# A change to a kernel

A Trainium2 kernel in Tile. Each change is traced through the code before it is run; then its result is given, and at the end why.

## The inputs

From the reference program:

~~~python
D_MODEL = 1024
BATCH = 1
SEQ = 512
DEPTH = 1
N_HEADS_A = 8
HEAD_DIM = 64
WIDTH_A = N_HEADS_A * HEAD_DIM
KV_RANK = 128
IDX_HEADS = 8
IDX_DIM = 64
TOPK_MAX = 256
N_HEADS_B = 8
WIDTH_B = N_HEADS_B * HEAD_DIM
BLOCK_Q = 128
N_BUCKETS = 32
MAX_EXACT = N_BUCKETS // 2
MAX_DISTANCE = 128
ATTN_SCALE = HEAD_DIM ** -0.5
IDX_SCALE = (IDX_HEADS ** -0.5) * (IDX_DIM ** -0.5)
N_GROUPS = 4
EXPERTS_PER_GROUP = 8
N_EXPERTS = N_GROUPS * EXPERTS_PER_GROUP
D_EXPERT = 256
TOP_K_INNER = 2
PLE_DIM = 256
EPS = 1e-6
_COLS = [
    ("q_a", WIDTH_A),
    ("c_kv", KV_RANK),
    ("q_idx", IDX_HEADS * IDX_DIM),
    ("k_idx", IDX_DIM),
    ("w_idx", IDX_HEADS),
    ("qkv_b", 3 * WIDTH_B),
    ("gate_a", D_MODEL),
    ("gate_b", D_MODEL),
]
IN_COLS = sum(c for _, c in _COLS)
DEPTH_2 = 2
GRID_W = 64
CTX_LEN = 256
N_MIXERS = 3
ROPE_BASE = 10000.0
Q_BLOCK = 128
N_MOD = 6
MLA_HEADS = 8
MLA_NOPE = 128
MLA_ROPE = 64
MLA_V = 128
MLA_Q_RANK = 384
MLA_KV_RANK = 256
def setup_inputs(seed=0):
    out = dict(first_inputs(seed))
    for name, value in second_inputs(seed + 1).items():
        if name != "x":
            out[name + "_2"] = value
    return out
def setup_inputs(seed=0):
    import zlib
    import numpy as np
    out = dict(_drawn_inputs(seed))
    spreads = {}
    factors = {'kv_norm': 2.857,
     'b_r1': 8.0,
     'b_r2': 6.365,
     'ple_norm': 5.958,
     'ctx_2': 3.842,
     'norm1_w_2': 6.856,
     'norm2_w_2': 6.493,
     'mla_q_norm_w_2': 8.0,
     'mla_kv_norm_w_2': 8.0,
     'mla_qn_w_2': 8.0,
     'mla_qr_w_2': 8.0,
     'mla_kn_w_2': 8.0,
     'mla_kr_w_2': 8.0,
     'hg_o_norm_w_2': 8.0}
    for name, (base, spread) in spreads.items():
        noise = np.random.default_rng([zlib.crc32(name.encode()), seed]).standard_normal(out[name].shape)
        drawn = base * np.exp(spread * noise) if base else spread * noise
        out[name] = jnp.asarray(drawn.astype(out[name].dtype))
    for name, factor in factors.items():
        out[name] = (out[name] * factor).astype(out[name].dtype)
    return out
~~~

## The kernel

This version passes the check below. Parts that the changes do not touch are left out, as marked.

~~~python
import math
from contextlib import ExitStack
import numpy as np
import concourse.bass as bass
import concourse.tile as tile
from concourse import mybir
F32 = mybir.dt.float32
F32R = mybir.dt.float32r
BF = mybir.dt.bfloat16
I32 = mybir.dt.int32
U32 = mybir.dt.uint32
AF = mybir.ActivationFunctionType
# ... lines 13 to 17 left out
S = 512
SC = 256
NT = S + SC
# ... lines 21 to 87 left out
def open_wp(k, raw=3, side="left"):
    k.RB = raw
    k.wp_pool = k.pool(name="wp", bufs=1, side=side)
# ... lines 91 to 150 left out
def lin(k, wh, wl, kc, xh, xl, outs, first=True, last=True):
    nc = k.nc
    for c in range(kc):
        for ps, sl in outs:
            nc.tensor.matmul(ps, wh[:, c], xh[:, c, sl], start=first and c == 0, stop=False)
            nc.tensor.matmul(ps, wh[:, c], xl[:, c, sl], start=False, stop=False)
        for ps, sl in outs:
            nc.tensor.matmul(ps, wl[:, c], xh[:, c, sl], start=False, stop=last and c == kc - 1)
def rsqrt(k, pool, out, src, scale):
    m = pool.tile([128, 16], F32, name="rsm", tag="rsm")[:, :out.shape[-1]]
    k.nc.vector.tensor_scalar(m, src, scale, EPS, op0=ALU.mult, op1=ALU.add)
    return rsqrt_of(k, pool, out, m)
def rsqrt_of(k, pool, out, m):
    nc = k.nc
    t = pool.tile([128, 16], F32, name="rst", tag="rst")[:, :out.shape[-1]]
    nc.scalar.activation(t, m, AF.Ln)
    nc.scalar.activation(out, t, AF.Exp, scale=-0.5)
    nc.vector.tensor_mul(out=t, in0=out, in1=out)
    nc.vector.tensor_mul(out=t, in0=t, in1=m)
    nc.vector.tensor_scalar(t, t, -0.5, 1.5, op0=ALU.mult, op1=ALU.add)
    return nc.vector.tensor_mul(out=out, in0=out, in1=t)
def rstd_sum(k, pool, x, kc, n, tag="", bufs=2):
    ss = pool.tile([128, n], F32, name="ss" + tag, tag="ss")
    for c in range(kc):
        add_square(k, pool, ss, x[:, c], c == 0, tag=tag, bufs=bufs)
    return ss
def add_square(k, pool, ss, x, first, scale=1.0, tag="", bufs=2, eng=None):
    nc = k.nc
    eng = eng or nc.vector
    if first:
        nc.scalar.activation(ss, x, AF.Square, scale=scale)
    else:
        sq = pool.tile([128, x.shape[-1]], F32, name="sq" + tag, tag="sq", bufs=bufs)
        nc.scalar.activation(sq, x, AF.Square, scale=scale)
        eng.tensor_tensor(out=ss, in0=ss, in1=sq, op=ALU.add)
def rstd_bcast(k, pool, psp, x, kc, n, width, tag=""):
    nc = k.nc
    nt = n // 128
    ss = rstd_sum(k, pool, x, kc, n, tag)
    pt = psp.tile([128, 512], F32, name="pst" + tag, tag="b")
    for t in range(nt):
        nc.tensor.matmul(pt[:, 2 * t:2 * t + 2], ss[:, t * 128:(t + 1) * 128], k.ones[:, :2], start=True, stop=True)
    r = pool.tile([128, 16], F32, name="r" + tag, tag="r")
    rsqrt(k, pool, r[:, :2 * nt], pt[:, :2 * nt], 1.0 / width)
    return [bcast(k, psp, r[:, 2 * t0:], min(nt - t0, 4)) for t0 in range(0, nt, 4)]
def bcast(k, psp, r, nt):
    pb = psp.tile([128, 512], F32, name="psb", tag="b")
    for t in range(nt):
        k.nc.tensor.matmul(pb[:, t * 128:(t + 1) * 128], r[:, 2 * t:2 * t + 1].to_broadcast([128, 128]),
                           cst(k, "ident"), start=True, stop=True)
    return pb[:, :nt * 128]
def split_to(k, hi, lo, src):
    nc = k.nc
    nc.scalar.copy(out=hi, in_=src)
    nc.vector.tensor_sub(out=lo, in0=src, in1=hi.bitcast(F32))
def norm_gain(k, pool, psp, x, n, gname, hi, lo, keep=None, tag=""):
    nc = k.nc
    pbs = rstd_bcast(k, pool, psp, x, 8, n, float(D), tag)
    for c in range(8):
        t = keep[:, c] if keep is not None else pool.tile([128, n], F32, name="nt" + tag, tag="nt")
        o = 0
        for pb in pbs:
            w = pb.shape[-1]
            nc.vector.scalar_tensor_tensor(t[:, o:o + w], x[:, c, o:o + w], vec(k, gname, c), pb,
                                           op0=ALU.mult, op1=ALU.mult)
            o += w
        if hi is not None:
            split_to(k, hi[:, c], lo[:, c], t)
def attention(k, x):
    nc, tc, I = k.nc, k.tc, k.I
    full = slice(0, S)
    with k.pool(name="gt", bufs=1, side="right") as gp:
        GT = gp.tile([128, 16, S], F32, name="GT")
        with k.pool(name="at", bufs=1) as ap, k.pool(name="adr", bufs=1, space=DRAM) as dr:
            st = attn_proj(k, x, ap, dr, GT)
            op = k.pool(name="ao", bufs=1, side="right")
            ot = op.__enter__()
            oa, ob = ot.tile([128, 4, S], F32, name="oa"), ot.tile([128, 4, S], F32, name="ob")
            last = attn_heads(k, st, oa, ob)
        with ExitStack() as es:
# ... lines 231 to 236 stand in the diff
                split_to(k, obH[:, j], obL[:, j], ob[:, j])
            with tc.issue_after(last[0].ins), tc.issue_after(last[1].ins):
                for m in range(8):
                    nc.scalar.activation(GT[:, 2 * m:2 * m + 2], GT[:, 2 * m:2 * m + 2], AF.Sigmoid)
                log_exp_table(k)
            gs = wstream(k, I["wbr"], range(16), 4)
            for m in range(8):
                for i, (oH, oL) in enumerate(((oaH, oaL), (obH, obL))):
                    _, wh, wl = next(gs)
                    py = pp.tile([128, S], F32, name="py")
                    lin(k, wh, wl, 4, oH, oL, [(py, full)])
                    nc.vector.tensor_mul(out=GT[:, 2 * m + i], in0=py, in1=GT[:, 2 * m + i])
# ... lines 249 to 255 stand in the diff
                    cs = slice(c, c + 4)
                    lin(k, wh[:, cs], wl[:, cs], 4, mH[:, cs], mL[:, cs], [(po, full)], c == 0, c == 4)
                    if c == 0 and m:
                        k.router.add(x, m - 1)
                nc.vector.tensor_add(out=x[:, m], in0=po, in1=x[:, m])
            k.router.add(x, 7)
        op.__exit__(None, None, None)
class Router:
    SQ = 144
    def __init__(self, k, pool):
# ... lines 266 to 280 stand in the diff
        for t in range(4):
            ts = slice(t * 128, (t + 1) * 128)
            nc.tensor.matmul(self.pr[:, t * 36:t * 36 + 36], x[:, c, ts], self.w[:, c], start=c + t == 0, stop=False,
                             skip_group_check=True)
        for t in range(4) if c > 5 else ():
            ts = slice(t * 128, (t + 1) * 128)
            self.last = nc.tensor.matmul(self.pr[:, self.SQ + 2 * t:self.SQ + 2 * t + 2], self.ss[:, ts],
                                         self.k.ones[:, :2], start=False, stop=c + t == 10, skip_group_check=True)
class Banks:
    def __init__(self, ps, tag, bufs):
        self.ps, self.tag, self.bufs = ps, tag, bufs
    def tile(self, shape, dt, name, tag=None):
        return self.ps.tile([128, 512], F32, name="bk_" + self.tag, tag=self.tag, bufs=self.bufs)
def attn_proj(k, x, ap, dr, GT):
    nc, tc, I = k.nc, k.tc, k.I
    full = slice(0, S)
    T = lambda name, *sh: ap.tile([128, *sh], F32, name=name)
    ckvT, qaT, qbT, kbT, vb = T("ckvT", S), T("qaT", 4, S), T("qbT", 4, S), T("kbT", 4, S), T("vb", 4, 512)
    cn, wuk, wuv, wi = T("cn", 4, 128), T("wuk", 4, 128), T("wuv", 8, 64), T("wi", 4, 8)
    acc = [None] + [T(f"acc{t}", (t + 1) * 128) for t in range(1, 4)]
    scr = dr.tile([128, 8, 640], F32, name="scr")
    with ExitStack() as es:
        Q = lambda name, bufs=1, **kw: es.enter_context(k.pool(name=name, bufs=bufs, **kw))
        hp, ps = Q("hp"), Q("aps", space=PSUM)
        mm = Banks(ps, "mm", 3)
        bank = lambda: ps.tile([128, 512], F32, name="ps_w", tag="w", bufs=2)
        hH, hL = hp.tile([128, 8, S], F32R, name="hH"), hp.tile([128, 8, S], F32R, name="hL")
        kiT, qiT = hp.tile([128, S], F32, name="kiT"), hp.tile([128, 4, S], F32, name="qiT")
        with k.pool(name="np", bufs=2) as wk, k.pool(name="tp", bufs=2) as tp:
            rb = tp.tile([32, 8], F32, name="rb", bufs=1)
            nc.gpsimd.dma_start(out=rb, in_=I["rel_bias"])
            t5 = tp.tile([32, 640], F32, name="t5", bufs=1)
            nc.gpsimd.dma_start(out=t5, in_=I["t5"])
            for h in range(8):
                fb = tp.tile([128, 640], F32, name="fb")
                for o, w in ((0, 320), (320, 320)):
                    pb = bank()
                    nc.tensor.matmul(pb[:, :w], rb[:, h:h + 1].to_broadcast([32, 128]), t5[:, o:o + w],
                                     start=True, stop=True)
                    nc.vector.tensor_copy(out=fb[:, o:o + w], in_=pb[:, :w])
                nc.gpsimd.dma_start(out=scr[:, h], in_=fb)
            nc.gpsimd.dma_start(out=wuk, in_=I["wuk"])
            nc.gpsimd.dma_start(out=wuv, in_=I["wuv"])
            norm_gain(k, wk, mm, x, S, "attn_norm", hH, hL)
            ws = wstream(k, I["win"], range(35), 8)
            def proj(n):
                for _ in range(n):
                    m, wh, wl = next(ws)
                    p = mm.tile(None, None, None)
                    lin(k, wh, wl, 8, hH, hL, [(p, full)])
                    if m == 0:
                        wiT = wk.tile([8, S], F32, name="wiT", tag="sq")
                        nc.scalar.activation(wiT, p[:8], AF.Copy, scale=IDX_SCALE)
                        pw = bank()
                        for t in range(4):
                            nc.tensor.transpose(pw[:, t * 8:t * 8 + 8], wiT[:, t * 128:(t + 1) * 128],
                                                cst(k, "ident")[:8, :8])
                        nc.vector.tensor_copy(out=wi, in_=pw[:, :32].rearrange("p (a b) -> p a b", a=4))
                    elif m == 1:
                        nc.scalar.copy(out=kiT, in_=p)
                    elif m < 6:
                        nc.scalar.copy(out=qiT[:, m - 2], in_=p)
                    elif m == 6:
                        raw = wk.tile([128, 1, S], F32, name="craw", tag="sq")
                        nc.scalar.copy(out=raw[:, 0], in_=p)
                        pb, = rstd_bcast(k, wk, mm, raw, 1, S, 128.0, "c")
                        nc.vector.scalar_tensor_tensor(ckvT, raw[:, 0], vec(k, "kv_norm"), pb,
                                                       op0=ALU.mult, op1=ALU.mult)
                    elif m < 11:
                        nc.scalar.activation(qaT[:, m - 7], p, AF.Copy, scale=0.125)
                    elif m < 15:
                        nc.scalar.activation(qbT[:, m - 11], p, AF.Copy, scale=0.125)
                    elif m < 19:
                        nc.scalar.copy(out=kbT[:, m - 15], in_=p)
                    else:
                        nc.scalar.copy(out=GT[:, m - 19], in_=p)
            proj(6)
            for t in range(3, 0, -1):
                n = (t + 1) * 128
                for h in range(8):
# ... lines 361 to 373 left out
                for _ in range(16):
# ... lines 375 to 382 left out
            for half in range(2):
                pv = [bank(), bank()]
                raw = [k.wp.tile([128, k.RN], F32, tag="raw", name="raw", bufs=k.RB) for _ in range(2)]
# ... lines 386 to 401 left out
def attn_heads(k, st, oa, ob):
    nc, tc, I = k.nc, k.tc, k.I
# ... lines 404 to 407 left out
    with k.pool(name="awk", bufs=2) as wk, k.pool(name="ahp", bufs=1, space=PSUM) as ps:
# ... lines 409 to 443 left out
            nc.vector.reciprocal(sm, sm)
            for t in range(3, -1, -1):
                o = slice(TO[t], TO[t] + (t + 1) * 128)
                nc.gpsimd.tensor_scalar(lg[:, o], lg[:, o], sm[:, t:t + 1], 1.0, op0=ALU.mult, op1=ALU.mult)
            return lg, last
        def dsa2(h, lg, _):
            r0 = 64 * (h % 2)
            pT = wk.tile([128, W], F32, name="pT", bufs=1)
            for js in ((0,), (1, 3), (2,)):
                pt = bank()
                for j in js:
                    o = JO[j] - JO[js[0]]
                    for t in range(j, 4):
                        nc.tensor.transpose(pt[:, o + (t - j) * 128:o + (t - j + 1) * 128],
                                            lg[:, TO[t] + j * 128:TO[t] + (j + 1) * 128], ident)
                n = sum(512 - 128 * j for j in js)
                nc.vector.tensor_copy(out=pT[:, JO[js[0]]:JO[js[0]] + n], in_=pt[:, :n])
            px = bank()
            for j in range(4):
                nc.tensor.matmul(px[:, j * 128:], cn[:, j], pT[:, JO[j]:JO[j] + 512 - 128 * j], start=j == 0, stop=j == 3)
            oT = wk.tile([128, S], F32, name="oT", bufs=1)
            nc.scalar.copy(out=oT, in_=px)
            nc.tensor.matmul(px[r0:r0 + 64], wuv[:, h], oT, start=True, stop=True)
            nc.vector.tensor_copy(out=oa[r0:r0 + 64, h // 2], in_=px[r0:r0 + 64])
        BK = ((0, 512), (512, 512), (1024, 256))
        two = lambda a, o, d: bass.AP(tensor=a.tensor, offset=a[:, o:o + 1].offset, ap=[list(a.ap[0]), [d, 2], [1, 128]])
        zat = lambda pz, j, o, n: pz[(0, 1, 2, 1)[j]][:, JO[j] % 512 + o:JO[j] % 512 + o + n]
        def sb1(h):
            r0 = 64 * (h % 2)
            pz = []
            ab = wk.tile([128, W], F32, name="ab")
            sp = wk.tile([128, W], F32, name="sp")
            for (o, n), js in zip(BK, ((0,), (1, 3), (2,))):
                p = ps.tile([128, 512], F32, name="ps_z", tag="z", bufs=4)
                pz.append(p)
                for j in js:
                    nc.tensor.matmul(p[:, JO[j] - o:JO[j] - o + 512 - 128 * j],
                                     kbT[r0:r0 + 64, h // 2, j * 128:(j + 1) * 128], qbT[r0:r0 + 64, h // 2, j * 128:],
                                     start=j < 3, stop=True, skip_group_check=j == 3)
                nc.scalar.activation(ab[:, o:o + n], p[:, :n], AF.Abs)
            nc.scalar.activation(ab, ab, AF.Exp, scale=-1.0)
            nc.scalar.activation(ab, ab, AF.Ln, bias=1.0)
            for (o, n), p in zip(BK, pz):
                nc.vector.scalar_tensor_tensor(sp[:, o:o + n], p[:, :n], 0.0, ab[:, o:o + n], op0=ALU.max, op1=ALU.add)
            for o, d in ((0, 512), (896, 128)):
                nc.gpsimd.tensor_tensor(out=two(sp, o, d), in0=two(sp, o, d),
                                        in1=cst(k, "sbmask")[:, None, :].to_broadcast([128, 2, 128]), op=ALU.mult)
            return pz, sp
        def sb2(h, po, pz, sp):
            r0 = 64 * (h % 2)
            for j in range(3, -1, -1):
                for jj in range(3, j - 1, -1):
                    n = 512 - 128 * jj
                    nc.tensor.matmul(zat(pz, j, (jj - j) * 128, n), cst(k, "tri") if jj == j else k.nones,
                                     sp[:, JO[jj]:JO[jj] + n], start=False, stop=jj == j, skip_group_check=True)
            at = wk.tile([128, W], F32, name="at", tag="ab")
            neg = cst(k, "sbneg")
            for (o, n), p, d in zip(BK, pz, (None, 384, None)):
                if d is None:
                    nc.vector.tensor_add(out=p[:, :128], in0=p[:, :128], in1=neg)
                else:
                    nc.vector.tensor_add(out=two(p, 0, d), in0=two(p, 0, d),
                                         in1=neg[:, None, :].to_broadcast([128, 2, 128]))
                last = nc.scalar.activation(at[:, o:o + n], p[:, :n], AF.Exp)
            for j in range(3, -1, -1):
                nc.tensor.matmul(po[r0:r0 + 64, j * 128:], vb[:, j, h * 64:h * 64 + 64],
                                 at[:, JO[j]:JO[j] + 512 - 128 * j], start=j == 3, stop=j == 0, skip_group_check=True)
            return last
        d, s = [dsa1(0), dsa1(1)], sb1(0)
        for h in range(8):
            dsa2(h, *d[h])
            if h < 6:
                d.append(dsa1(h + 2))
            s_next = sb1(h + 1) if h < 7 else None
            if h % 2 == 0:
                po = ps.tile([128, 512], F32, name="ps_o", tag="o", bufs=1)
            last = sb2(h, po, *s)
            if h % 2:
                nc.scalar.copy(out=ob[:, h // 2], in_=po)
            s = s_next
# ... lines 524 to 529 stand in the diff
    ident = cst(k, "ident")
# ... lines 531 to 539 stand in the diff
        bank = lambda tag, bufs: ps.tile([128, 512], F32, name="mps_" + tag, tag=tag, bufs=bufs)
# ... lines 541 to 555 stand in the diff
        tokF, wS, rS = slot[:, 0], slot[:, 1], slot[:, 2]
        with k.pool(name="mr", bufs=1) as rp:
            f2 = lambda name, *sh: rp.tile([128, *sh], F32, name=name)
            hnt = [rp.tile([128, D], F32, name="hnt", bufs=4) for t in range(4)]
            nc.gpsimd.dma_start(out=br, in_=I["br"].partition_broadcast(128))
            nc.gpsimd.dma_start(out=iota, in_=I["iota"].partition_broadcast(128))
            rsqrt(k, rp, r, pr[:, Router.SQ:Router.SQ + 8], 1.0 / D)
            lg = f2("lg", 4, 36)
            for t in range(4):
                V.scalar_tensor_tensor(lg[:, t], pr[:, t * 36:t * 36 + 36], r[:, 2 * t:2 * t + 1], br,
                                       op0=ALU.mult, op1=ALU.add)
            bc = lambda a, n: a[:, :, None].to_broadcast([128, 4, n])
            row = lambda a, n: a[:, None, :].to_broadcast([128, 4, n])
            g4, e32 = lg[:, :, 0:4], lg[:, :, 4:36].rearrange("p t (g i) -> p t g i", g=4)
            def first_max(v, n, rank, name):
                mx, eq, fr, oh = f2(name + "m", 4), f2(name + "e", 4, n), f2(name + "f", 4), f2(name + "o", 4, n)
                V.reduce_max(mx, v, axis=AX.X)
                V.tensor_tensor(out=eq, in0=v, in1=bc(mx, n), op=ALU.is_equal)
                V.tensor_mul(out=eq, in0=eq, in1=row(rank, n))
                V.reduce_max(fr, eq, axis=AX.X)
                V.tensor_tensor(out=oh, in0=eq, in1=bc(fr, n), op=ALU.is_equal)
                return mx, oh
            gm, goh = first_max(g4, 4, cst(k, "rank4"), "g")
            ge = f2("ge", 4, 4)
            V.tensor_sub(out=ge, in0=g4, in1=bc(gm, 4))
            exp = nc.scalar.activation(ge, ge, AF.Exp)
            for t in range(4):
                h = hnt[t]
                for q in range(2):
                    pt = bank("t", 2)
                    for c in range(4):
                        with tc.issue_after(k.router.last.ins):
                            nc.tensor.transpose(pt[:, c * 128:(c + 1) * 128], x[:, 4 * q + c, t * 128:(t + 1) * 128],
                                                ident)
                    with tc.issue_after(exp.ins) if t > 1 else ExitStack():
                        nc.scalar.copy(out=h[:, q * 512:(q + 1) * 512], in_=pt)
                nc.sync.dma_start(out=hn[t * 128:(t + 1) * 128], in_=h)
            em = f2("em", 4, 4, 8)
            V.tensor_mul(out=em, in0=e32, in1=goh[:, :, :, None].to_broadcast([128, 4, 4, 8]))
            e8 = f2("e8", 4, 8)
            V.reduce_sum(e8, em.rearrange("p t g i -> p t i g"), axis=AX.X)
            v1, o1 = first_max(e8, 8, cst(k, "rank8"), "p")
            e8b = f2("e8b", 4, 8)
            V.scalar_tensor_tensor(e8b, o1, -3e38, e8, op0=ALU.mult, op1=ALU.add)
            v2, o2 = first_max(e8b, 8, cst(k, "rank8"), "q")
            A = f2("A", 2, 4, 32)
            for i, o in enumerate((o1, o2)):
                V.tensor_mul(out=A[:, i].rearrange("p t (g i) -> p t g i", g=4),
                             in0=goh[:, :, :, None].to_broadcast([128, 4, 4, 8]),
                             in1=o[:, :, None, :].to_broadcast([128, 4, 4, 8]))
            At = rp.tile([128, 4, 32], BF, name="At")
            V.tensor_add(out=At, in0=A[:, 0], in1=A[:, 1])
            pp = bank("t", 2)
            for t in range(4):
                for v in range(t + 1):
                    nc.tensor.matmul(pp[:, t * 32:t * 32 + 32], k.strib if v == t else k.onesb, At[:, v],
                                     start=v == 0, stop=v == t)
            Ai, w2 = f2("Ai", 2, 4, 2, 32), f2("w2", 2, 4, 2)
            At_, R = [rp.tile([128, 2, 4, w], F32R, name=n) for n, w in (("At_", 32), ("R", 128))]
            for i in range(2):
                V.tensor_mul(out=At_[:, i], in0=A[:, i], in1=cst(k, "tokid")[:, :, None].to_broadcast([128, 4, 32]))
            pos, tmp, pr_ = f2("pos", 4, 32), f2("tmp", 2, 4, 32), f2("pr_", 2, 4)
            V.tensor_copy(out=pos, in_=pp[:, :128].rearrange("p (a b) -> p a b", a=4))
            V.tensor_mul(out=tmp, in0=A, in1=pos[:, None].to_broadcast([128, 2, 4, 32]))
            V.reduce_sum(pr_, tmp, axis=AX.X)
            pk = bank("t", 2)
            for i in range(2):
                V.tensor_tensor(out=R[:, i].rearrange("p t (a b) -> p t a b", a=2),
                                in0=iota[:, None, None, :64].to_broadcast([128, 4, 2, 64]),
                                in1=pr_[:, i, :, None, None].to_broadcast([128, 4, 2, 64]), op=ALU.is_equal)
                for t in range(4):
                    nc.tensor.matmul(pk[:, :32], R[:, i, t], At_[:, i, t], start=i + t == 0, stop=i + t == 4)
            for j in range(2):
                V.tensor_copy(out=tokS[64 * j:64 * j + 64], in_=pk[64 * j:64 * j + 64, j:32:2])
            pg, ex, den = f2("pg", 4), f2("ex", 4), f2("den", 4)
            V.tensor_sub(out=ex, in0=v2, in1=v1)
            nc.scalar.activation(ex, ex, AF.Exp)
            V.reduce_sum(pg, ge, axis=AX.X)
            V.reciprocal(pg, pg)
            V.tensor_scalar(den, ex, 1.0, None, op0=ALU.add)
            V.reciprocal(den, den)
            V.tensor_mul(out=w2[:, 0, :, 0], in0=den, in1=pg)
            V.tensor_mul(out=w2[:, 1, :, 0], in0=w2[:, 0, :, 0], in1=ex)
            for i in range(2):
                nc.gpsimd.tensor_copy(out=w2[:, i, :, 1], in_=r[:, 0:8:2])
            pw = bank("t", 2)
            for i in range(2):
                V.tensor_mul(out=Ai[:, i], in0=A[:, i, :, None].to_broadcast([128, 4, 2, 32]),
                             in1=w2[:, i, :, :, None].to_broadcast([128, 4, 2, 32]))
                for t in range(4):
                    nc.tensor.matmul(pw[:, :64], R[:, i, t].bitcast(F32),
                                     Ai[:, i, t].rearrange("p a b -> p (a b)"), start=i + t == 0, stop=i + t == 4)
            ov, nov = f2("ov", 2, 4), f2("nov", 1)
            V.tensor_scalar(ov, pr_, float(CAP), None, op0=ALU.is_ge)
            V.reduce_sum(nov, ov, axis=AX.XY)
            pn = bank("t", 2)
            nc.tensor.matmul(pn[:, :1], k.ones, nov, start=True, stop=True)
            V.tensor_copy(out=novi, in_=pn[:, :1])
            pw = pw[:, :64].rearrange("p (a b) -> p a b", a=2)
            for j in range(2):
                h = slice(64 * j, 64 * j + 64)
                V.tensor_copy(out=slot[h, 0], in_=pk[h, j:32:2])
                V.tensor_copy(out=slot[h, 1:], in_=pw[h, :, j:32:2])
            wo = f2("wo", 2, 4)
            V.tensor_mul(out=wo, in0=w2[:, :, :, 0], in1=ov)
            for t in range(4):
                V.tensor_scalar(rest[:, t], A[:, 0, t], wo[:, 0, t:t + 1], None, op0=ALU.mult)
                V.scalar_tensor_tensor(rest[:, t], A[:, 1, t], wo[:, 1, t:t + 1], rest[:, t],
                                       op0=ALU.mult, op1=ALU.add)
        gp = P("mhg", 2)
        def gather(p):
            hg = gp.tile([128, D], F32, name="hg")
            d = nc.gpsimd.indirect_dma_start(out=hg, out_offset=None, in_=hn,
                                             in_offset=bass.IndirectOffsetOnAxis(ap=tokS[:, p:p + 1], axis=0))
# ... lines 670 to 676 stand in the diff
        def combine(yh, yl, at):
            for c in range(8):
                pc = bank("c", 2)
                nc.tensor.matmul(pc, yh[:, c * 128:(c + 1) * 128], at, start=True, stop=False)
                nc.tensor.matmul(pc, yl[:, c * 128:(c + 1) * 128], at, start=False, stop=True)
                V.tensor_add(out=x[:, c], in0=pc, in1=x[:, c])
        late = None
        for p in range(NE // 2):
            hg, _ = got[p] if p < 2 else gather(p)
            hT = sp.tile([128, 8, 128], F32, name="hT")
            for q in range(2):
                pt = bank("t", 2)
                for c in range(4):
                    nc.tensor.transpose(pt[:, c * 128:(c + 1) * 128], hg[:, (4 * q + c) * 128:(4 * q + c + 1) * 128],
                                        ident)
                V.tensor_mul(out=hT[:, 4 * q:4 * q + 4], in0=pt.rearrange("p (a b) -> p a b", a=4), in1=gain(q, 128))
            if p == 10:
                with tc.issue_after(silu.ins):
                    context(k, cp, bank, mod, cx)
            wg = [ahead[e] if e < len(ahead) else weights(e) for e in (2 * p, 2 * p + 1)]
            pu = bank("u", 1)
            for c in range(8):
                for j in range(2):
                    nc.tensor.matmul(pu[64 * j:64 * j + 64], hT[:, c, 64 * j:64 * j + 64], wg[j][0][:, c],
                                     start=c == 0, stop=c == 7)
            sg = sp.tile([128, 256], F32, name="sg")
            silu = nc.scalar.activation(sg, pu[:, :256], AF.Silu, scale=rS[:, p:p + 1])
            V.scalar_tensor_tensor(sg, pu[:, 256:], rS[:, p:p + 1], sg, op0=ALU.mult, op1=ALU.mult)
            if late:
                combine(*late)
            pt = bank("t", 2)
            for f_ in range(2):
                nc.tensor.transpose(pt[:, f_ * 128:(f_ + 1) * 128], sg[:, f_ * 128:(f_ + 1) * 128], ident)
            hd = sp.tile([128, 2, 128], F32, name="hd")
            V.tensor_copy(out=hd.rearrange("p a b -> p (a b)"), in_=pt[:, :256])
            yh, yl, at = [sp.tile([128, w_], F32R, name=n, tag=n + str(p % 2), bufs=1)
                          for n, w_ in (("yh", D), ("yl", D), ("at", S))]
            V.tensor_scalar(at, iota, tokF[:, p:p + 1], None, op0=ALU.is_equal)
            for q in range(2):
                py = bank("y", 2)
                for f_ in range(2):
                    for j in range(2):
                        nc.tensor.matmul(py[64 * j:64 * j + 64], hd[:, f_, 64 * j:64 * j + 64],
                                         wg[j][1][:, f_, q * 512:(q + 1) * 512], start=f_ == 0, stop=f_ == 1)
                h, l = yh[:, q * 512:(q + 1) * 512], yl[:, q * 512:(q + 1) * 512]
                nc.scalar.activation(h, py, AF.Copy, scale=wS[:, p:p + 1])
                V.scalar_tensor_tensor(l, py, wS[:, p:p + 1], h.bitcast(F32), op0=ALU.mult, op1=ALU.subtract)
            late = yh, yl, at
        combine(*late)
        k.silu = silu
class Stats:
    def __init__(self, k, pool, n, fast=False):
        self.k, self.pool, self.n, self.fast = k, pool, n, fast
        self.ss = pool.tile([128, n], F32, name=f"ss{n}")
        self.rb = pool.tile([128, n], F32, name=f"rb{n}")
        self.i, self.bank, self.pt = 0, None, None
    def add(self, x):
        i, self.i = self.i, (self.i + 1) % 8
        nc = self.k.nc
        sq = self.ss if i == 0 else self.pool.tile([128, S], F32, name="sqs", bufs=5 if self.fast else 2)[:, :self.n]
        self.last = nc.scalar.activation(sq, x, AF.Square)
        if i == 0:
            self.parts = [sq]
        elif i == 7 or i == 4 and self.fast:
            self.parts.append(sq)
        else:
            eng = nc.vector if i > 4 and self.fast else nc.gpsimd
            eng.tensor_tensor(out=self.parts[-1], in0=self.parts[-1], in1=sq, op=ALU.add)
        if self.bank and (i == 6 or i == 3 and self.fast):
            self.sums()
    def sums(self):
        nt, start, stop = self.n // 128, self.pt is None, self.i == 0 and len(self.parts) == 1
        if start:
            self.pt = self.tile()
        p = self.parts.pop(0)
        for t in range(nt):
            self.k.nc.tensor.matmul(self.pt[:, 2 * t:2 * t + 2], p[:, t * 128:(t + 1) * 128],
                                    self.k.ones[:, :2], start=start and t == 0, stop=stop and t == nt - 1)
    def finish(self, bank=None):
        k, nt = self.k, self.n // 128
# ... lines 757 to 763 left out
    def tile(self, *a, **kw):
        return self.bank()
# ... lines 766 to 777 left out
def context(k, pool, bank, mod, cx):
    nc = k.nc
    class B:
        def tile(self, *a, **kw):
            return bank("t", 2)
    nt = SC // 128
    ss = pool.tile([128, SC], F32, name="ssc")
    for j in range(8):
# ... lines 786 to 791 left out
        nc.scalar.activation(c if j else ss, c, AF.Square)
        if j:
            nc.gpsimd.tensor_tensor(out=ss, in0=ss, in1=c, op=ALU.add)
    split_to(k, cx.hi[:, :, SC:], cx.lo[:, :, SC:], mod[:, 0:8])
    pt = bank("t", 2)
    for t in range(nt):
        nc.tensor.matmul(pt[:, 2 * t:2 * t + 2], ss[:, t * 128:(t + 1) * 128], k.ones[:, :2],
# ... lines 799 to 803 left out
    nc, tc, I = k.nc, k.tc, k.I
# ... lines 805 to 850 left out
def ctx_products(k, cx, raw, rp, ps):
# ... lines 852 to 854 left out
    ss, sq, bias = raw[:, 6].rearrange("p (a b) -> p a b", a=3), raw[:, 7, :SC], raw[:, 7, SC:SC + 12]
    bias = bias.rearrange("p (a b) -> p a b", a=6)
    for m, p in mla_in(k, B, cx.hi, cx.lo):
# ... lines 858 to 860 left out
        for i, (o, n) in enumerate(GROUPS):
            if m == o:
                A.activation(ss[:, i], raw[:, m, CX], AF.Square)
            elif o < m < o + n:
                A.activation(sq, raw[:, m, CX], AF.Square)
                nc.gpsimd.tensor_tensor(out=ss[:, i], in0=ss[:, i], in1=sq, op=ALU.add)
    cx.r, mr = rp.tile([128, 16], F32, name="rcx"), rp.tile([128, 16], F32, name="mcx")
    pt = B.tile(None, None, None)
    for i, (o, n) in enumerate(GROUPS):
        for t in range(2):
            nc.tensor.matmul(pt[:, 4 * i + 2 * t:4 * i + 2 * t + 2], ss[:, i, t * 128:(t + 1) * 128], k.ones[:, :2],
# ... lines 872 to 878 left out
def ple(k, x, cx, mod, raw, rp, ps, Q):
    nc, tc, I = k.nc, k.tc, k.I
# ... lines 881 to 884 left out
    ap, wk, ep = Q("pla"), Q("plw", 2), Q("ple")
# ... lines 886 to 897 left out
    with k.pool(name="plh", bufs=1) as hp:
# ... lines 899 to 904 left out
        for m, wh, wl in wstream(k, I["wplg"], range(8), 8):
            pg, pq = mm.tile(None, None, None), mm.tile(None, None, None)
            lin(k, wh, wl, 8, hH, hL, [(pg, full)])
            _, wh, wl = next(ps_)
# ... lines 909 to 936 left out
def ada(k, bank, pool, layer):
    nc = k.nc
    mod = k.cp.tile([128, 48, 2], F32, name=f"mod{layer}")
    for g in range(12):
# ... lines 941 to 955 left out
        if g // 2 in (1, 4):
            gain = vec(k, ("n1", "n2")[g // 8] + f"_{layer}", 4 * (g % 2), 4)
# ... lines 958 to 974 left out
def ple_mla(k, x, cx, mod):
    nc, tc, I = k.nc, k.tc, k.I
    with ExitStack() as es:
        P = lambda name, bufs=1, **kw: es.enter_context(k.pool(name=name, bufs=bufs, **kw))
        rp = P("mlr", side="right")
# ... lines 980 to 982 left out
        lp = k.pool(name="mlc", bufs=1, side="right")
        with ExitStack() as e2:
            Q = lambda name, bufs=1, **kw: e2.enter_context(k.pool(name=name, bufs=bufs, **kw))
            ps = Q("mlp", space=PSUM, side="right")
# ... lines 987 to 1001 left out
        def prepared():
            lp.__exit__(None, None, None)
            o.append(P("mlo", side="right").tile([128, 2, 4, NT], F32R, name="o1"))
# ... lines 1005 to 1013 left out
        pp = P("mlq", 2, space=PSUM, side="right")
# ... lines 1015 to 1020 left out
        for (m, wh, wl), (_, parts) in zip(wstream(k, I["mwo"], [m for m, _ in order], 8), order):
# ... lines 1022 to 1045 left out
    nc, tc, I = k.nc, k.tc, k.I
# ... lines 1047 to 1083 left out
def mla_heads(k, lat, ps, hp_, wk, adp, out, prepared):
    nc, tc, I = k.nc, k.tc, k.I
# ... lines 1086 to 1091 left out
    def pair(hp):
# ... lines 1093 to 1098 left out
        T = lambda name, *sh: [hp_.tile([128, *sh], F32R, name=name + n) for n in "HL"]
        return qw, kw, T("qn", 2, NT), T("kn", 2, NT), hp_.tile([128, 2, NT], F32R, name="qr"), \
            hp_.tile([128, 6, 256], F32, name="vn")
    def prep1(pr, t, after=None):
# ... lines 1103 to 1184 left out
    def att2(pr, hp, i, t, st):
        vn = pr[5]
        _, sc, p, nk = st
# ... lines 1188 to 1202 left out
    for t in range(6):
        st.append(prep1(prs[0], t))
# ... lines 1205 to 1212 left out
    at = (0, 1, 3, 5, 7, 9)
    for hp in range(4):
        if hp < 3:
            prs.append(pair(hp + 1))
        for u, (i, t) in enumerate(units):
# ... lines 1218 to 1220 left out
            late.append((prs[hp], hp, i, t, s))
# ... lines 1222 to 1236 left out
def ffn(k, x, c, mod, w13, w2):
    nc, tc, I = k.nc, k.tc, k.I
# ... lines 1239 to 1241 left out
    with ExitStack() as es:
        P = lambda name, bufs=1, **kw: es.enter_context(k.pool(name=name, bufs=bufs, **kw))
        fp, pp = P("ffp"), P("ffq", 1, space=PSUM)
# ... lines 1245 to 1249 left out
        for half in range(2):
            g13 = wstream(k, w13, range(22 * half, 22 * half + 22), 8)
            for f in range(11):
                pg = []
                for tag in ("g", "u"):
                    with ExitStack() as e2:
                        for ins in k.stx.last if half == f == 0 and c is None else ():
                            e2.enter_context(tc.issue_after(ins.ins))
                        _, wh, wl = next(g13)
                    pg.append((wh, wl, [(bank(tag), full)] + ([(bank(tag + "c")[:, :SC], CX)] if c is not None else [])))
                if half == f == 0:
# ... lines 1261 to 1266 left out
                    wk = P("ffw", 2)
# ... lines 1268 to 1275 left out
                for (g, sl), (u, _) in zip(pg[0][2], pg[1][2]):
# ... lines 1277 to 1312 left out
def hgrn(k, x, c, mod):
    nc, tc, I = k.nc, k.tc, k.I
    V = nc.vector
    with ExitStack() as es:
        P = lambda name, bufs=1, **kw: es.enter_context(k.pool(name=name, bufs=bufs, **kw))
        op = P("hgo", side="right")
        oT = op.tile([128, 8, S], F32, name="oT")
        ap = P("hgv", side="right")
# ... lines 1321 to 1325 left out
        pp = P("hgp", 6, space=PSUM, side="right")
        k.stx.bank = lambda: pp.tile([128, 512], F32, name="st", bufs=2)
        pl = []
        for h in (6, 7):
# ... lines 1330 to 1335 left out
            for m in range(4 if h == 6 else 8):
                if m >= len(pl):
                    pl.append(pp.tile([128, 512], F32, name="pl"))
# ... lines 1339 to 1345 left out
def hgrn_heads(k, x, c, mod, Q, lb, oml, oT, ap):
    nc, tc, I = k.nc, k.tc, k.I
# ... lines 1348 to 1350 left out
    pa_ = k.pool(name="hga", bufs=1, side="right")
    p_ = pa_.__enter__()
    aH, aL = [p_.tile([128, 8, NT], F32R, name="a" + n) for n in "HL"]
    with k.pool(name="hgt", bufs=1, side="right") as np_, k.pool(name="hgq", bufs=1, space=PSUM) as pp:
# ... lines 1355 to 1390 left out
    wk = Q("hgk", 1)
    ws = wstream(k, I["hgw"], range(32), 8)
    T = lambda name, *sh, bufs=1: wk.tile([128, *sh], F32, name=name, bufs=bufs)
# ... lines 1394 to 1397 left out
    def gates(h):
        q, G = T("q", S, bufs=2), T("G", S, bufs=2)
        KK, EE, SG, TT = T("KK", 2, NT, bufs=2), T("EE", 2, NT, bufs=2), T("SG", 2, NT + 1), T("TT", 2, 6, bufs=2)
        _, wh, wl = next(ws)
# ... lines 1402 to 1404 left out
        _, wh, wl = next(ws)
# ... lines 1406 to 1410 left out
        for d in range(2):
            _, wh, wl = next(ws)
# ... lines 1413 to 1416 left out
            lt.append(pl)
# ... lines 1418 to 1449 left out
    def scan(h, q, G, KK, EE, TT, fill=None):
# ... lines 1451 to 1527 left out
        sq = T("sq", S)
        A.activation(sq, po, AF.Square)
        pn = bank("a", 3)
        nc.tensor.matmul(pn, k.ones, sq, start=True, stop=True)
        A.activation(sq, pn, AF.Ln, bias=k.eps, scale=1.0 / 128)
        A.activation(sq, sq, AF.Exp, scale=-0.5)
        V.scalar_tensor_tensor(oT[:, h], po, vec(k, "onorm"), sq, op0=ALU.mult, op1=ALU.mult)
        G_.tensor_tensor(out=oT[:, h], in0=oT[:, h], in1=G, op=ALU.mult)
    g, fill = gates(0), None
    for h in range(8):
        n = gates(h + 1) if h < 7 else None
        if h == 6:
            pa_.__exit__(None, None, None)
            pa_ = k.pool(name="hgx", bufs=1, side="right")
# ... lines 1542 to 1546 left out
    for _ in fill:
        pass
    return *late, lambda: pa_.__exit__(None, None, None)
def program(tc, I, out):
    nc = tc.nc
    k = K()
    with ExitStack() as es:
# ... lines 1554 to 1563 left out
        open_wp(k, 2, "right")
# ... lines 1565 to 1573 left out
def prep(inp):
# ... lines 1575 to 1589 left out
    A["wr"] = rows_P(np.concatenate([g["w_r1"][0], g["w_r2"][0].transpose(1, 0, 2).reshape(D, 32)], 1))
# ... lines 1591 to 1639 left out
    k.nc, k.tc, k.I = nc, tc, I
# ... lines 1641 to 1673 left out
    I = {n: nc.dram_tensor("in_" + n, a.shape, mybir.dt.from_np(a.dtype), kind="ExternalInput").ap()
         for n, a in arrays.items()}
# ... lines 1676 to 1681 left out
~~~

## The check

Each version is built for the chip and then run in the instruction-level simulator with its race detector on. The run must end, and the outputs must be finite and agree with the reference within bounds. A version can fail by a data race, a semaphore race, a deadlock, NaN or inf, wrong values, a read of memory that it has not written, or a refusal by the build. The simulator fills memory that was never written with NaN and refuses most reads of bytes that still belong to an earlier tile. Tile gives a tile its slot at its first write; tiles of one tag take their slots in the order in which the code first writes them, while other ready work may be reordered; a deadlock over slots is found when the kernel is built.

## Change 1, to the kernel above

~~~diff
--- before.py
+++ after.py
@@ -231,6 +231,7 @@
             Q = lambda name, bufs=1, **kw: es.enter_context(k.pool(name=name, bufs=bufs, **kw))
             mp, wk, pp = Q("mp"), Q("mwk", 3), Q("mpp", 3, space=PSUM)
             mH, mL = mp.tile([128, 8, S], F32R, name="mH"), mp.tile([128, 8, S], F32R, name="mL")
+            k.router = Router(k, mp)
             oaH, oaL, obH, obL = [mp.tile([128, 4, S], F32R, name=n) for n in ("oaH", "oaL", "obH", "obL")]
             for j in range(4):
                 split_to(k, oaH[:, j], oaL[:, j], oa[:, j])
@@ -249,7 +250,6 @@
                 mt = wk.tile([128, S], F32, name="mt")
                 nc.gpsimd.tensor_tensor(out=mt, in0=GT[:, 2 * m], in1=GT[:, 2 * m + 1], op=ALU.add)
                 split_to(k, mH[:, m], mL[:, m], mt)
-            k.router = Router(k, wk)
             for m, wh, wl in wstream(k, I["wout"], range(8), 8):
                 po = pp.tile([128, S], F32, name="po")
                 for c in (0, 4):
@@ -266,15 +266,16 @@
         self.k, self.pool = k, pool
         self.ps = k.pool(name="mpr", bufs=1, space=PSUM, side="right")
         self.pr = self.ps.__enter__().tile([128, 512], F32, name="pr")
-        self.w = pool.tile([128, 8, 36], F32, name="wr", bufs=1)
+        self.w = pool.tile([128, 8, 36], F32, name="wr")
+        self.sq = [pool.tile([128, S], F32, name="sqr", bufs=4) for _ in range(4)]
         k.nc.gpsimd.dma_start(out=self.w, in_=k.I["wr"])
         k.nc.gpsimd.tensor_tensor(out=self.w, in0=self.w, in1=vec(k, "ffn_norm", 0, 8)[:, :, None].to_broadcast(
             [128, 8, 36]), op=ALU.mult)
     def add(self, x, c):
         nc = self.k.nc
-        sq = self.pool.tile([128, S], F32, name="sqr", bufs=2)
+        sq = self.sq[c % 2]
         if c in (0, 7):
-            self.ss = sq = self.pool.tile([128, S], F32, name="ssr", bufs=2)
+            self.ss = sq = self.sq[2 + c % 2]
         nc.scalar.activation(sq, x[:, c], AF.Square)
         if sq is not self.ss:
             nc.gpsimd.tensor_tensor(out=self.ss, in0=self.ss, in1=sq, op=ALU.add)
@@ -524,6 +525,7 @@
     return d[7][1], last
 NE = 32
 CAP = 64
+PLACE = [1, 0, 2, 3, 4, 1, 0] + [3, 2, 1, 4] + [3, 0, 2, 1, 4] * 4 + [3]
 def moe(k, x, mod, cx):
     nc, tc, I = k.nc, k.tc, k.I
     V = nc.vector
@@ -531,9 +533,7 @@
     with ExitStack() as es:
         P = lambda name, bufs=1, **kw: es.enter_context(k.pool(name=name, bufs=bufs, **kw))
         mp = P("mo")
-        wps = [None] * 5
-        for i in (4, 2, 3, 0, 1):
-            wps[i] = P("mw%d" % i, side="right")
+        wps = [P("mw%d" % i, side="right") for i in range(5)]
         pr = k.router.pr
         es.push(k.router.ps)
         ps = P("mps", 1, space=PSUM)
@@ -541,15 +541,13 @@
         f = lambda name, *sh: mp.tile([128, *sh], F32, name=name)
         hn = k.dram.tile([S, D], F32, name="hn")
         def weights(e, q=nc.sync):
-            p = wps[e % 5]
+            p = wps[PLACE[e]]
             a = p.tile([128, 8, 512], F32, name="wgu")
             q.dma_start(out=a, in_=I["wgu"][e])
             b = p.tile([128, 2, D], F32, name="wdn")
             k.moe_end = q.dma_start(out=b, in_=I["wdn"][e])
             return a, b
-        ahead = [None] * 5
-        for e in (0, 2, 4, 1):
-            ahead[e] = weights(e)
+        ahead = [weights(e) for e in range(4)]
         r, br = f("r", 8), f("br", 36)
         rest, novi, iota = f("rest", 4, 32), mp.tile([128, 1], I32, name="novi"), f("iota", S)
         tokS, slot = mp.tile([128, NE // 2], I32, name="tokS"), f("slot", 3, NE // 2)
@@ -670,7 +668,7 @@
             return hg, d
         got = [gather(0), gather(1)]
         with tc.issue_after(got[1][1].ins):
-            ahead[3] = weights(3, nc.gpsimd)
+            ahead.append(weights(4, nc.gpsimd))
         moe_rest(k, x, hn, r, rest, novi, bank)
         sp, cp = P("msp", 2), P("mcx")
         gain = lambda q, n: vec(k, "ffn_norm", 4 * q, 4)[:, :, None].to_broadcast([128, 4, n])
~~~

### Trace

1. Hunks in order.
- `k.router = Router(k, mp)` now stands right after `mH`, `mL`. The later `Router(k, wk)` is gone.
- In `Router.__init__`, `wr` loses `bufs=1`, and four `sqr` tiles of [128, 512] F32 are made in the pool passed in (`bufs=4`).
- `add` takes `self.sq[c % 2]` for squares and `self.sq[2 + c % 2]` for the sum at c = 0 and 7, in place of fresh `sqr` and `ssr` tiles.
- `PLACE` is a new table, indexed by expert.
- Pools `mw0`..`mw4` (SBUF, right) open in numeric order rather than 4, 2, 3, 0, 1.
- `weights` uses `wps[PLACE[e]]`. `ahead` holds experts 0..3 from sync, and expert 4 is appended from the gpsimd queue.

2. Where does the Router's new pool live?
`mp` comes from `Q("mp")`, so `bufs=1` and it is entered on `es`. `k.router.add(x, 7)` is printed as the last line inside that `with ExitStack()` block, so `self.w` and `self.sq` are used only while `mp` is open. `moe` reads `k.router.pr` and `k.router.last`. The first is a PSUM tile of `mpr`, whose pool is closed by `es.push(k.router.ps)` in `moe`, not by attention's `es`. No SBUF tile of the Router is read after `mp` closes. `wr` without `bufs` inherits 1 from `mp`, the same count as before.

3. Space in attention.
Before, the Router took `wr` 8*36*4 = 1152 bytes, `sqr` 2 x 2048 and `ssr` 2 x 2048 in `wk`. After, it takes 1152 and 4 x 2048 in `mp`. Both pools are open together on the same stack, so the sum is equal and nothing grows.

4. PSUM with the Router created earlier.
`mp, wk, pp` are entered first, then `mpr` on the right, in both versions. -free: The `ahp` pool of `attn_heads` has closed before this block. `pr` is first written at `add(x, 0)`, so creation alone takes no slot.

5. What do the Router's moved gpsimd instructions meet?
`k.nc.gpsimd.dma_start(out=self.w, in_=k.I["wr"])` is followed by an in-place multiply of `self.w` by `vec(k, "ffn_norm", 0, 8)`. Both operands are SBUF, which GpSimd may use. The bytes may have belonged to `at` or `awk`, now closed, so the first write carries waits on their last accessors. Could that block attention's own gpsimd work, such as the `tensor_scalar` on `lg`? Those come earlier in program order, and they do not depend on the DMA. The `issue_after(last[...])` blocks cover only the sigmoids and `log_exp_table`, which come later on the Activation queue. No cycle forms. Does the multiply see landed data? It is a tracked read after write on `self.w`, and it waits for the DMA's completion semaphore.

6. `add` by hand.
- c = 0: `self.ss = sq = self.sq[2]`. Square goes into it. `sq is not self.ss` is false, so there is no add.
- c = 1: `sq = self.sq[1]`, square, then gpsimd adds it into `sq[2]`.
- c = 2: `self.sq[0]`, the same.
- c = 3: `self.sq[1]` again. The Activation write must follow the gpsimd read of c = 1. It is the same tile object, so the overlap is seen as a write after read and gets a wait.
- c = 6: `self.sq[0]` added into `sq[2]`, which now holds squares 0..6. The matmuls for t = 0..3 read `self.ss` = `sq[2]`.
- c = 7: 2 + 7 % 2 = 3, so `self.ss = self.sq[3]` holds only the square of chunk 7. The matmuls read that with `start=False`; `stop` comes at c + t = 10, thus t = 3.
The total is 0..6 plus 7, the intended sum. A wrong index such as 2 for c = 7 would still have been ordered, but it does not occur.

7. Slots of tag `sqr`.
The first writes come in the order sq[2], sq[1], sq[0], sq[3], while creation order is 0..3. Could an out-of-order first write starve? Four tiles share four slots, so no first write needs a release, and order is irrelevant. Every tile is written before it is read, since ACTIVATE Square fills all 512 columns.

8. `pr` bits.
The first Router matmul has `start` at c + t = 0. The Trainium skill (PSUM) says such a matmul clears the bank's bits over the quadrants written, and later ones without the flag overwrite where clear and add where set. Columns 0..143 and 144..151 are disjoint, and no flag changed.

9. Length and content of `PLACE`.
7 + 4 + 20 + 1 = 32, so indices 0..31 are valid. Expert to place:
0→1, 1→0, 2→2, 3→3, 4→4, 5→1, 6→0, 7→3, 8→2, 9→1, 10→4, 11→3, 12→0, 13→2, 14→1, 15→4, 16→3, 17→0, 18→2, 19→1, 20→4, ..., 30→4, 31→3.

10. Does some pair need one place twice?
Each place has one buffer for `wgu` and one for `wdn`, and both experts of a pair are read together in the `pu` matmuls. Pairs: (1,0), (2,3), (4,1), (0,3), (2,1), (4,3), (0,2), (1,4), (3,0), (2,1), (4,3), (0,2), (1,4), (3,0), (2,1), (4,3). All are distinct.

11. Does each reuse wait on an earlier pair only?
- p = 2: expert 5 on place 1 waits for expert 0, pair 0.
- p = 3: expert 6 waits for 1 (pair 0), expert 7 for 3 (pair 1).
- p = 4: 8 waits for 2, 9 for 5 (pair 2).
- p = 5: 10 waits for 4, 11 for 7 (pair 3).
- p = 6: 12 waits for 6, 13 for 8 (pair 4).
- p = 15: 30 waits for 25 (pair 12), 31 for 26 (pair 13).
Each load on sync waits only on finished-able pairs, so the queue cannot lock.

12. The list `ahead`.
It has experts 0..3 from `weights(e) for e in range(4)`, then `append(weights(4, nc.gpsimd))`, giving length 5. The append runs before `for p in range(NE // 2)`. In the loop `e < len(ahead)` picks 0..4, and index equals expert. At p = 2 expert 4 comes from `ahead`, expert 5 is loaded fresh.

13. Can the four early sync loads block the `hn` stores behind them?
Their first tiles in `mw0`..`mw3` may overlie the closed `gt` and `ao` regions or attention's `mp`. Those wait on attention's end, which does not depend on `hn`. Expert 4 rides the gpsimd queue behind the second gather, on a place never used before. The plain copy has equal dtypes, legal on that queue.

14. Pool order and space in `moe`.
Each `mw` pool is 16384 + 8192 = 24576 bytes in any order, so the total is the same. All sit on the right and `es` leaves in reverse. Concurrent pools never share bytes, so only which closed region each place overlies changes, and Tile orders that. `moe_rest` is left out; its call is unchanged and passes no weight pool.

15. Forecast.
No fault was met. The riskiest new access is the rewriting of `self.sq[c % 2]` by the Activation engine while gpsimd may still read it; it is the same persistent tile, so the wait on gpsimd reading `in1=sq` closes it. Next is `PLACE`, closed by the pair enumeration in step 10. The remaining doubt lies in unseen lines of `moe_rest` and the scheduler's slot handling. The version is expected to pass.

Verdict before the run: it passes the check (chance of passing: 92 in 100).

### Result

The version passed the check.

## Why change 1 passed

A near version deadlocked:

~~~text
DeadlockException: Deadlock detected!
Tile wgu_4781 (needed by I-4782, InstDMACopy from kernel.py::546) is waiting for a slot of tag 'wgu' (without tag= or offset=, a tile's tag is its name) of pool 'mw1' (bufs=1); all of that tag's slots are held by wgu_3977.
Tile wdn_4783 (needed by I-4784, InstDMACopy from kernel.py::548) is waiting for a slot of tag 'wdn' (without tag= or offset=, a tile's tag is its name) of pool 'mw1' (bufs=1); all of that tag's slots are held by wdn_3979.
[cut]
~~~

From that version to this one:

~~~diff
--- before.py
+++ after.py
@@ -268,5 +268,5 @@
         self.pr = self.ps.__enter__().tile([128, 512], F32, name="pr")
         self.w = pool.tile([128, 8, 36], F32, name="wr")
-        self.sq = [pool.tile([128, S], F32, name="sqr") for _ in range(4)]
+        self.sq = [pool.tile([128, S], F32, name="sqr", bufs=4) for _ in range(4)]
         k.nc.gpsimd.dma_start(out=self.w, in_=k.I["wr"])
         k.nc.gpsimd.tensor_tensor(out=self.w, in0=self.w, in1=vec(k, "ffn_norm", 0, 8)[:, :, None].to_broadcast(
~~~

The easiest place to break is the slot count of tag `sqr`. `Router(k, mp)` puts its tiles in `mp`, whose pool default is `bufs=1`, and four tiles named `sqr` share one tag. All four are kept in `self.sq`, and two must live together: at c = 1 the Square writes `self.sq[1]`, then gpsimd adds it into `self.sq[2]`, the running sum begun at c = 0. `bufs=4` gives each tile its own slot.

The near version lacks only that argument. There `self.sq[2]` takes the single slot at c = 0. `self.sq[1]` needs it at c = 1, but it is freed only after the last accessor of `self.sq[2]`, and the add that reads `self.sq[1]` is one of these: a cycle.

The printed message names `wgu_4781` and `wdn_4783` in `mw1`, held by `wgu_3977` and `wdn_3979`. Likely these are experts 5 and 0, both on place 1: with the Router stuck, its sums in `pr` never complete, `hn` (whose transposes stand under `tc.issue_after(k.router.last.ins)`) is never written, and pair 0 never frees its weights. The part that would name `sqr` is cut, but the one differing line is in the Router. The same `weights` code builds here, so `PLACE` is not the cause.

The deciding rule, slots shared by tag and taken at first write, comes from the task's statement of Tile and the code.

On a chip. No chip run of this version is shown, and a pass in the simulator leaves that open.

The trace in hindsight. The forecast was right. Step 7 decided it: four `sqr` tiles on four slots, so no first write waits for a release. Step 6 supplied the lifetimes, with `self.sq[2]` live from c = 0 through the matmuls at c = 6. Recounted: `PLACE` has 32 entries, the 16 pairs of step 10 are right, and so are the waits listed in step 11 and the 24576 bytes per place. Step 15 ranked the rewriting of `self.sq[c % 2]` as riskiest, while the near run shows the slot count was. Step 5 guessed which closed pools lay under the new bytes, and step 14 left `moe_rest` unseen; the pass shows only that neither led to a fault in this simulator run.

To carry over. When tiles are moved from per-call allocation into a list built once in a `bufs=1` pool, count how many with the same name are live together and check that `bufs` covers them. When a deadlock message names weight tiles far downstream, look also for a stuck producer upstream.
